# A change to a kernel

A Trainium2 kernel in raw Bass. Each change is traced through the code before it is run; then its result is given, and at the end why.

## The inputs

From the reference program:

~~~python
D_MODEL = 1024
BATCH = 1
SEQ = 512
DEPTH = 2
N_A_LAYERS = DEPTH // 2
N_B_LAYERS = DEPTH - N_A_LAYERS
PLE_DIM = 256
NORM_EPS = 1e-6
DN_HEADS = 8
DN_DK = 128
DN_DV = 128
DN_CONV = 4
DN_CHUNK = 64
DN_QK = DN_HEADS * DN_DK
DN_V = DN_HEADS * DN_DV
DN_IN = 2 * DN_QK + 2 * DN_V + 2 * DN_HEADS
DIL_CONFIGS = ((128, 1), (512, 4), (2048, 16))
N_ATT_GROUPS = len(DIL_CONFIGS)
HEAD_DIM = 128
Q_PER_GROUP = 4
KV_PER_GROUP = 2
Q_REP = Q_PER_GROUP // KV_PER_GROUP
ATT_BLOCK = 128
ALIBI_MAX = 8.0
Q_WIDTH = N_ATT_GROUPS * Q_PER_GROUP * HEAD_DIM
KV_WIDTH = N_ATT_GROUPS * 2 * KV_PER_GROUP * HEAD_DIM
ATT_OUT = Q_PER_GROUP * HEAD_DIM
MOE_GROUPS = 4
MOE_EXPERTS_PER_GROUP = 8
MOE_EXPERTS = MOE_GROUPS * MOE_EXPERTS_PER_GROUP
MOE_TOPK = 2
MOE_HIDDEN = 512
MOE_BLOCK = 128
kernel_name = 'yoco_deltanet_dilated_hmoe'
~~~

The reference program's inputs, by name, type and shape:

~~~text
x: float32 [1, 512, 1024]
p: float32 [2, 1, 512, 256]
a_norm: float32 [1, 1024]
a_w_in: float32 [1, 1024, 4112]
a_conv: float32 [1, 4, 3072]
a_A_log: float32 [1, 8]
a_dt_bias: float32 [1, 8]
a_o_norm: float32 [1, 128]
a_w_out: float32 [1, 1024, 1024]
kv_norm: float32 [1024]
w_kv: float32 [1024, 1536]
k_norm: float32 [3, 128]
b_norm: float32 [1, 1024]
b_w_q: float32 [1, 1024, 1536]
b_q_norm: float32 [1, 3, 128]
b_w_out: float32 [1, 512, 1024]
ffn_norm: float32 [2, 1024]
w_router_group: float32 [2, 1024, 4]
b_router_group: float32 [2, 4]
w_router_expert: float32 [2, 1024, 32]
b_router_expert: float32 [2, 32]
w1: float32 [2, 32, 1024, 512]
w3: float32 [2, 32, 1024, 512]
w2: float32 [2, 32, 512, 1024]
ple_norm: float32 [2, 1024]
w_ple_gate: float32 [2, 1024, 1024]
w_ple_proj: float32 [2, 256, 1024]
~~~

## The kernel

This version passes the check below. Parts that the changes do not touch are left out, as marked.

~~~python
from contextlib import ExitStack
import concourse.bass as bass
from concourse import mybir
import numpy as np
F32 = mybir.dt.float32
BF16 = mybir.dt.bfloat16
I32 = mybir.dt.int32
ACT = mybir.ActivationFunctionType
ALU = mybir.AluOpType
AX = mybir.AxisListType
P = 128
D = 1024
SEQ = 512
NT = SEQ // P
DC = D // P
HALF = 512
# ... lines 17 to 19 left out
CONV = 4
QKV = 3 * HEADS * DK
GROUPS, QPG, KVPG, HD = 3, 4, 2, 128
DILS, WINDOW = (1, 4, 16), 128
MG, ME = 4, 8
EXPERTS = MG * ME
PAIRS = EXPERTS // 2
FF = 512
FC = FF // P
SLOTS = 64
BIG = 1e30
# ... lines 31 to 33 left out
def wait(eng, sem, value):
    if isinstance(value, int) and value <= 0:
        return
    eng.wait_ge(sem, value)
class Chain:
    def __init__(self, eng, sem, start=0):
        self.eng, self.sem, self.n, self.start = eng, sem, 0, start
    def link(self, ins):
        self.n += 1
        ins.then_inc(self.sem, 1)
        self.eng.wait_ge(self.sem, self.start + self.n)
class Ring:
# ... lines 46 to 48 left out
    def load(self, sp, slot, dst, src):
        if self.free[slot]:
            sp.wait_ge(*self.free[slot])
        sp.dma_start(dst, src).then_inc(self.landed[slot], 16)
    def arrived(self, pe, slot, i=0):
        pe.wait_ge(self.landed[slot], (self.takes[slot] + 1 + i) * 16)
    def taken(self, slot, sem, value):
        self.takes[slot] += 1
        self.free[slot] = (sem, value)
# ... lines 58 to 65 left out
PIECES, SLOTS_IN_RING = 6, 10
TURN = 5
GATE = 0
LOGITS, ODD = MG + EXPERTS, 64
# ... lines 70 to 77 left out
def load_expert_pair(k, layer, pair, load):
    for m, (w, chunks) in enumerate(((k.w1, DC), (k.w3, DC), (k.w2, FC))):
        src = w[layer].rearrange("(q e) (p c) n -> q p e (c n)", e=2, c=chunks)
        for half in range(2):
            load(2 * m + half,
                 src[bass.ds(pair, 1), :, :, half * 2048:(half + 1) * 2048].rearrange("q p e x -> (q p) e x"))
def of_both(memory):
    return memory.rearrange("p (e x) -> p e x", e=2)
def prefetch_experts(sp, k, layer, slots=range(RING)):
    def load(m, src):
        if m in slots:
            k.R.load(sp, m, of_both(slot_memory(k, m)), src)
    load_expert_pair(k, layer, 0, load)
def prefetch_second(sp, k, layer, m, dead):
    def load(piece, src):
        if piece == m:
            sp.dma_start(of_both(slot_memory(k, piece_slot(1, m)[0])), src).then_inc(k.landed_more[m], 16)
    sp.wait_ge(*dead)
    load_expert_pair(k, layer, 1, load)
# ... lines 97 to 105 stand in the diff
        k.sem(f"{tag}_{name}") for name in
        ("ss", "ss_odd", "var", "std", "rstd", "xn", "xn_odd", "turned", "xnT", "xnT_odd"))
    return s
def norm_chunk(pe, s, c):
    pe.wait_ge(s.xnT_odd if c % 2 else s.xnT, c // 2 + 1)
def norm_scalar(act, k, s, gain, fresh=True, meanwhile=None, banks=DC):
# ... lines 112 to 115 left out
    for c in range(1, DC, 2):
        act.wait_ge(s.turned, c + 1)
        act.activation(k.xnT[:, c, :], k.bank[c % banks][:, :], ACT.Copy, scale=gain[:, c:c + 1]).then_inc(s.xnT_odd, 1)
def norm_scalar_rows(act, k, s, arrived=None, tiles=range(0, NT, 2)):
# ... lines 120 to 126 left out
    for t in range(1, NT, 2):
        act.activation(k.xn[:, t, :], k.H[:, t, :], ACT.Copy, scale=k.rstd[:, t:t + 1]).then_inc(s.xn_odd, 1)
def load_sqrt_table(act, k):
    act.activation(k.scrap[:, :], k.eps, ACT.Sqrt)
def norm_vector(dve, k, s, gain, fresh=True, banks=DC):
    if fresh:
        norm_vector_rows(dve, k, s)
    for c in range(0, DC, 2):
        dve.wait_ge(s.turned, c + 1)
        dve.tensor_scalar(k.xnT[:, c, :], k.bank[c % banks][:, :], gain[:, c:c + 1], None,
                          ALU.mult).then_inc(s.xnT, 1)
def norm_vector_rows(dve, k, s, arrived=None, tiles=range(1, NT, 2)):
# ... lines 139 to 145 left out
    dve.tensor_scalar(k.var[:, :], k.ss[:, :], 1.0 / D, EPS, ALU.mult, ALU.add).then_inc(s.var, 1)
# ... lines 147 to 156 left out
def variance(dve, k, s, by_scalar, by_vector):
    dve.wait_ge(s.ss_odd, by_vector)
    dve.wait_ge(s.ss, by_scalar)
    dve.tensor_scalar(k.var[:, :], k.ss[:, :], 1.0 / D, EPS, ALU.mult, ALU.add).then_inc(s.var, 1)
# ... lines 161 to 166 left out
def raw_chunk_scalar(act, k, s, c, gain, banks):
    act.wait_ge(s.turned, c + 1)
    act.activation(k.xnT[:, c, :], k.bank[c % banks][:, :], ACT.Copy, scale=gain[:, c:c + 1]).then_inc(s.xnT_odd, 1)
def raw_chunk_vector(dve, k, s, c, gain, banks):
    dve.wait_ge(s.turned, c + 1)
    dve.tensor_scalar(k.xnT[:, c, :], k.bank[c % banks][:, :], gain[:, c:c + 1], None, ALU.mult).then_inc(s.xnT, 1)
def turn_residual(pe, k, s, banks):
    for c in range(DC):
        if c >= banks:
            norm_chunk(pe, s, c - banks)
        for t in range(NT):
            last = pe.transpose(k.bank[c % banks][:, t * P:(t + 1) * P], k.H[:, t, c::DC], k.ident)
        last.then_inc(s.turned, 1)
# ... lines 180 to 189 left out
def gate_semaphores(k):
    g = norm_semaphores(k, "dg")
    g.x = [(k.sem(f"dg_x{t}"), 16) for t in range(NT)]
    (g.early, g.late, g.cb, g.ab, g.eb, g.shifted, g.es, g.ln, g.eA, g.glog, g.sums, g.eG, g.diff, g.steps,
     g.acts) = (
        k.sem(f"dg_{name}") for name in
# ... lines 196 to 198 left out
def gates_tensor(pe, k, g):
    pe.wait_ge(g.early, k.n_early)
# ... lines 201 to 208 left out
def gates_sums(pe, k, g):
# ... lines 210 to 212 left out
    pe.matmul(k.bank[3][:, NT * HEADS:2 * NT * HEADS], k.ones, glog, start=True, stop=True).then_inc(g.sums, 1)
def gates_scalar(act, k, g):
    norm_scalar_rows(act, k, g, g.x)
    act.wait_ge(g.early, k.n_early)
    norm_scalar(act, k, g, k.g_a, fresh=False)
    act.activation(k.consts_b[:, 0, :], k.ones, ACT.Copy).then_inc(g.cb, 1)
    act.activation(k.consts_b[:, 1, :], k.before, ACT.Copy).then_inc(g.cb, 1)
# ... lines 220 to 226 left out
    act.wait_ge(g.sums, 1)
# ... lines 228 to 233 left out
def gates_vector(dve, k, g):
    norm_vector_rows(dve, k, g, g.x)
    dve.wait_ge(g.early, k.n_early)
# ... lines 237 to 265 left out
FIRST_LEVEL = BLOCK.bit_length() - 1
# ... lines 267 to 269 left out
def load_half_head(k, h, what):
    half = k.R.flat(what).rearrange("p (b x) -> p b x", b=2)[:, h % 2, :]
    return half, k.w_heads[h, what]
def delta_semaphores(k):
    s = Net()
    (s.proj_qk, s.proj_vz, s.conv, s.conv_v, s.cstep, s.sil, s.sil_v, s.sil_z, s.sq, s.ssq, s.grow, s.gB,
     s.clip, s.ln, s.rn, s.qkn, s.grams, s.turned, s.dec, s.eg, s.kt, s.L, s.A, s.qg, s.vstep, s.zeroed,
     s.exported, s.blocks, s.init, s.inv, s.flipped, s.returned, s.C, s.tok, s.v_turned, s.X, s.Xs, s.Y, s.Vs,
     s.Z, s.Ts, s.W, s.nW, s.u, s.us, s.dS, s.St, s.o, s.osq, s.oss, s.ln_o, s.rn_o, s.og_step, s.og) = (
         k.sem(f"dn_{name}") for name in
# ... lines 280 to 284 left out
    s.qk_landed = [k.sem(f"dn_qk_landed{i}") for i in range(2)]
    s.vz_landed = [k.sem(f"dn_vz_landed{i}") for i in range(2)]
    s.inverse = [k.sem(f"dn_inverse{i}") for i in range(2)]
    return s
def invert_blocks(pool, k, s, g):
    part = slice(64 * g, 64 * (g + 1))
    L = k.Lb[part, :].rearrange("p (i j) -> p i j", i=BLOCK)
    T = k.Tb[part, :].rearrange("p (i j) -> p i j", i=BLOCK)
# ... lines 293 to 307 left out
def delta(k, loads, following):
    g = gate_semaphores(k)
    done, added = k.sem("dn_done"), k.sem("dn_added")
    s = delta_semaphores(k)
    R = k.R
    bank = k.bank
# ... lines 314 to 319 left out
    with nc_block(k) as block:
        @block.tensor
        def _(pe):
# ... lines 323 to 397 left out
            def recur(h, rest):
                T, V = k.T[:, h % 2, :, :], k.V[:, h % 2, :, :]
# ... lines 400 to 485 left out
        def _(dve):
            def conv(x, out, at, arrived, stepped, finished):
# ... lines 488 to 491 left out
                for n in range(1, CONV):
                    dve.wait_ge(s.cstep, stepped + n)
                    ins = dve.scalar_tensor_tensor(out[:, n:], x[:, 0:SEQ - n], tap(CONV - 1 - n), out[:, n:],
# ... lines 495 to 558 left out
            def recur(h):
                T, V = k.T[:, h % 2, :, :], k.V[:, h % 2, :, :]
                for l in range(JOINS):
# ... lines 562 to 567 left out
                    else:
                        dve.wait_ge(s.Z, h + 1)
                        even = blocks(T, FIRST_LEVEL, 0)
# ... lines 571 to 574 left out
                    odd = blocks(V, FIRST_LEVEL + l, 1)
# ... lines 576 to 608 left out
        def _(act):
# ... lines 610 to 673 left out
        def _(pool):
# ... lines 675 to 680 left out
        def _(sp):
            per = P // BLOCK
            def weights(h, what):
# ... lines 684 to 686 left out
                dst, src = load_half_head(k, h, what)
# ... lines 688 to 714 left out
            def w_out(n):
                sp.wait_ge(*((s.proj_qk, 2 * HEADS) if n == 0 else (s.proj_vz, 2 * HEADS)))
                sp.dma_start(R.flat(n).rearrange("p (h n) -> p h n", h=HEADS),
                             k.w_out[:, :, n * HALF:(n + 1) * HALF]).then_inc(R.landed[n], 16)
# ... lines 719 to 747 left out
def feature_semaphores(k, tag):
    s = norm_semaphores(k, tag)
    (s.proj, s.sq, s.sums, s.ln, s.rn, s.out, s.scaled, s.vproj, s.v, s.xh, s.xh_odd, s.xq) = (
        k.sem(f"{tag}_{name}") for name in
        ("proj", "sq", "sums", "ln", "rn", "out", "scaled", "vproj", "v", "xh", "xh_odd", "xq"))
    return s
def attend_semaphores(k):
    s = Net()
    (s.S, s.biased, s.peak, s.exp, s.inv, s.prob, s.turned, s.PTa, s.PTb, s.O, s.out, s.dist, s.w_out, s.done,
     s.added) = (
        k.sem(f"at_{name}") for name in
# ... lines 759 to 761 left out
def square(act, k, s, n, bank):
    act.wait_ge(s.proj, n + 1)
    if n >= 2:
        act.wait_ge(s.sums, n - 1)
    act.activation(k.sqr[:, n % 2, :], bank[:, :], ACT.Square).then_inc(s.sq, 1)
def root(act, k, s, n, bank):
    act.wait_ge(s.sums, n + 1)
# ... lines 769 to 781 left out
        out, bank, rnorm = in_residues(out), residues(bank[:, :]), residues(rnorm)
    else:
        bank = bank[:, :]
    dve.scalar_tensor_tensor(out, bank, gain, rnorm, ALU.mult, ALU.mult).then_inc(s.out, 1)
class Keys:
# ... lines 787 to 791 left out
    def units(self):
        return [(0, d) for d in range(NT)] + [(1, d) for d in range(NT)]
    def tensor(self, pe):
        k, s, bank = self.k, self.s, self.k.bank
        norm_tensor(pe, k, s)
        def sums(j):
# ... lines 798 to 800 left out
            pe.matmul(bank[4 + j % 2][:, :], k.ones, k.sqr[:, j % 2, :], start=True, stop=True).then_inc(s.sums, 1)
# ... lines 802 to 827 left out
    def scalar(self, act):
        k, s, bank = self.k, self.s, self.k.bank
        norm_scalar_rows(act, k, s)
        for c in range(1, DC, 2):
            act.wait_ge(s.turned, c + 1)
            act.activation(k.xhT[:, c, :], bank[c][:, :], ACT.Copy).then_inc(s.xh_odd, 1)
            act.wait_ge(s.xh_odd, c // 2 + 1)
            act.activation(k.xnT[:, c, :], k.xhT[:, c, :], ACT.Copy, scale=k.g_kv[:, c:c + 1]).then_inc(s.xnT_odd, 1)
# ... lines 836 to 840 left out
        act.wait_ge(s.xnT, DC // 2)
        for c in range(DC):
            act.activation(k.xhT[:, c, :], k.xhT[:, c, :], ACT.Copy, scale=k.g_b[:, c:c + 1]).then_inc(s.xq, 1)
    def vector(self, dve):
        k, s, bank = self.k, self.s, self.k.bank
        norm_vector_rows(dve, k, s)
        for c in range(0, DC, 2):
# ... lines 848 to 850 left out
            dve.tensor_scalar(k.xnT[:, c, :], k.xhT[:, c, :], k.g_kv[:, c:c + 1], None, ALU.mult).then_inc(s.xnT, 1)
# ... lines 852 to 861 left out
def attention(k, load_out, following):
    kv, q, s = feature_semaphores(k, "kf"), feature_semaphores(k, "qf"), attend_semaphores(k)
    keys = Keys(k, kv)
    bank, R = k.bank, k.R
# ... lines 866 to 879 left out
    with nc_block(k) as block:
        @block.tensor
        def _(pe):
            def sums(n):
                pe.wait_ge(q.sq, n + 1)
                wait(pe, q.ln, n)
                pe.matmul(bank[SUMS][:, :], k.ones, k.sqr[:, n % 2, :], start=True, stop=True).then_inc(q.sums, 1)
# ... lines 887 to 904 left out
            def output(out, u, chunks, first, last):
                t, n = place(u)
                w = R.flat(3).rearrange("p (h n) -> p h n", h=QPG)
                for c in chunks:
                    ins = pe.matmul(out[:, :], k.aoT[:, c, t * P:(t + 1) * P], w[:, c, n * HALF:(n + 1) * HALF],
                                    start=(c == first), stop=(c == last), skip_group_check=True)
                    if c == last:
                        ins.then_inc(s.done, 1)
# ... lines 913 to 947 left out
            for b in range(-2, NB):
# ... lines 949 to 955 left out
                else:
# ... lines 957 to 960 left out
                    if unit >= 2:
                        pe.wait_ge(s.added, unit - 1)
# ... lines 963 to 973 left out
            for u in range(2 * NT):
                if u in (3, 4):
                    pe.wait_ge(s.added, 2 * NT - 4 + u)
# ... lines 977 to 983 left out
        def _(dve):
# ... lines 985 to 1009 left out
            def add(out_bank, u, times):
# ... lines 1011 to 1013 left out
                if times > 2 * NT:
                    dve.wait_ge(s.added, u + 1)
                dve.tensor_tensor(out, out, out_bank[:, :], ALU.add).then_inc(s.added, 1)
# ... lines 1017 to 1039 left out
        def _(act):
# ... lines 1041 to 1050 left out
            for b in range(-2, NB):
                if b >= 0:
                    act.wait_ge(s.turned, b + 1)
                    wait(act, s.O, b)
                    act.activation(k.PTa, bank[TURNED][:, :], ACT.Copy).then_inc(s.PTa, 1)
# ... lines 1056 to 1059 left out
                if b >= 0:
                    act.wait_ge(s.O, b + 1)
                    act.activation(k.aoT[:, blocks[b][0], blocks[b][1]::4], bank[OUT][:, 0:P],
                                   ACT.Copy).then_inc(s.out, 1)
# ... lines 1064 to 1067 left out
        def _(sp):
            sp.wait_ge(kv.vproj, 2 * NT)
            load_out(sp, s.w_out, R.landed[5])
            following(sp, (s.biased, 2 * NB), (s.out, NB))
# ... lines 1072 to 1082 stand in the diff
        norm_chunk(pe, s, c)
# ... lines 1084 to 1095 stand in the diff
        for u in range(t):
            pe.matmul(out, k.ones_b, k.M[:, u, :], start=(u == 0), stop=False)
        pe.matmul(out, k.before_b, k.M[:, t, :], start=(t == 0), stop=True)
    out = k.bank[1][:, NT * EXPERTS:(NT + 1) * EXPERTS]
# ... lines 1100 to 1105 stand in the diff
        squares_scalar(act, k, s, t)
        raw_chunk_scalar(act, k, s, t + 1, gain, DC)
    deviation(act, k, s)
    for c in range(5, DC, 2):
        raw_chunk_scalar(act, k, s, c, gain, DC)
    act.wait_ge(s.rstd, 1)
    for t in range(1, NT, 2):
        act.activation(k.xn[:, t, :], k.H[:, t, :], ACT.Copy, scale=k.rstd[:, t:t + 1]).then_inc(s.xn_odd, 1)
    act.wait_ge(s.sums, 1)
    act.wait_ge(s.cleared, 1)
# ... lines 1116 to 1123 stand in the diff
    for t in range(1, NT, 2):
        squares_vector(dve, k, s, t)
        raw_chunk_vector(dve, k, s, t - 1, gain, DC)
    variance(dve, k, s, NT // 2, NT // 2)
    raw_chunk_vector(dve, k, s, 4, gain, DC)
    inverse_deviation(dve, k, s)
    raw_chunk_vector(dve, k, s, 6, gain, DC)
# ... lines 1131 to 1133 left out
    dve.wait_ge(s.sums, 1)
    odd = slice(ODD, ODD + LOGITS)
    dve.tensor_copy(k.by_expert[odd, :], k.bank[1][odd, :]).then_inc(s.odd, 1)
    ch = s.chain = Chain(dve, s.steps)
    places = k.place.rearrange("p (t s) -> p t s", t=NT)
    dve.tensor_copy(k.aux[:, :, :, 0:2], bcast(places, 2, PAIRS)).then_inc(s.places, 1)
# ... lines 1140 to 1172 left out
def route_pool(pool, k, s):
    pool.memset(k.by_expert[32:ODD, :], 0.0).then_inc(s.cleared, 1)
    pool.wait_ge(s.cleared, 1)
    pool.tensor_tensor(k.both[:, :], k.ident[:, 0:LOGITS], k.ident[:, ODD:ODD + LOGITS], ALU.add).then_inc(s.both, 1)
    pool.memset(k.xg[:, :], 0.0).then_inc(s.blank, 1)
def weigh_tokens(dve, k, s):
# ... lines 1179 to 1188 left out
    parts = k.aux[:, :, :, 2:8].rearrange("p t q (e s) -> p t q e s", e=2)
# ... lines 1190 to 1193 left out
    dve.tensor_tensor(parts[:, :, :, :, 2], weights, parts[:, :, :, :, 1], ALU.subtract).then_inc(s.parts, 1)
def count_passes(dve, k, s, layer):
# ... lines 1196 to 1200 left out
    dve.tensor_scalar(k.extra[:, layer:layer + 1], k.most_i[:, :], SLOTS.bit_length() - 1,
                      None, ALU.logical_shift_right).then_inc(s.extra, 1)
# ... lines 1203 to 1207 left out
def expert_semaphores(k, tag):
    s = Net()
    (s.slots, s.shift, s.ids, s.weighed, s.held, s.index, s.weight, s.weight_now, s.xg, s.xturned, s.xT, s.half0, s.half2,
     s.half4, s.h1, s.h3, s.silu, s.hidden, s.hidden_turned, s.hT, s.yps, s.y, s.hi, s.rest, s.mid, s.low, s.Sb,
     s.spread, s.added, s.fetching) = (
         k.sem(f"{tag}_{name}") for name in
# ... lines 1214 to 1217 left out
def build_slots(dve, k, s, pair, i, alone=False):
# ... lines 1219 to 1228 left out
def identify_tokens(pe, k, s, pair, i, alone=False):
# ... lines 1230 to 1233 left out
        last = pe.matmul(k.bank[4][:, 0:2], k.slot1h[:, t, :],
                         k.aux[:, t, bass.ds(pair, 1), 0:2].rearrange("p q s -> p (q s)"),
                         start=(t == 0), stop=(t == NT - 1))
# ... lines 1237 to 1239 left out
        last = pe.matmul(k.bank[5][:, 0:6], k.slot1h[:, t, :],
                         k.aux[:, t, bass.ds(pair, 1), 2:8].rearrange("p q s -> p (q s)"),
                         start=(t == 0), stop=(t == NT - 1))
    last.then_inc(s.weighed, 1)
def place_slots(dve, k, s, pair, i, alone=False):
# ... lines 1245 to 1251 left out
def weigh_slots(dve, k, s, pair, i):
    dve.wait_ge(s.weighed, i + 1)
    for e in range(2):
        half = slice(e * SLOTS, (e + 1) * SLOTS)
        last = dve.tensor_reduce(k.slot_weight[half, bass.ds(pair, 1)], k.bank[5][half, 3 * e:3 * e + 3], AX.X, ALU.add)
    last.then_inc(s.weight, 1)
def fetch_rows(pool, k, s, layer, i, alone=False):
# ... lines 1259 to 1262 left out
    pool.indirect_dma_start(
        out=k.xg[:, :], out_offset=None, in_=k.rows[layer][:, :],
        in_offset=bass.IndirectOffsetOnAxis(ap=k.index[:, 0:1], axis=0),
        bounds_check=SEQ - 1, oob_is_err=False).then_inc(s.xg, 16)
# ... lines 1267 to 1272 left out
        last = pe.transpose(k.bank[4 + half][:, c * P:(c + 1) * P], k.xg[:, 4 * half + c::DC], k.ident)
    last.then_inc(s.xturned, 1)
def evacuate_rows(dve, k, s, layer, i, half):
    dve.wait_ge(s.xturned, 2 * i + half + 1)
# ... lines 1277 to 1288 left out
def mark_tokens(dve, k, s, pair, i, alone=False):
# ... lines 1290 to 1295 left out
    dve.tensor_scalar(k.Sb[:, :], k.token[:, :], k.held[:, bass.ds(pair, 1)], None, ALU.is_equal).then_inc(s.Sb, 1)
def split_results(dve, k, s, i):
    for n in range(2):
        y, parts = halves_of(k, n)
        dve.wait_ge(s.hi, 2 * i + n + 1)
        dve.tensor_tensor(y, y, parts[0], ALU.subtract).then_inc(s.rest, 1)
    for n in range(2):
        y, parts = halves_of(k, n)
        dve.wait_ge(s.mid, 2 * i + n + 1)
        dve.tensor_tensor(parts[2], y, parts[1], ALU.subtract).then_inc(s.low, 1)
def add_results(dve, k, s, i, js):
    for j in js:
# ... lines 1308 to 1310 left out
        dve.tensor_tensor(out, out, k.bank[6 + j % 2][:, :], ALU.add).then_inc(s.added, 1)
def add_last(dve, k, s, i):
    for m in range(2 * NT):
# ... lines 1314 to 1316 left out
        dve.tensor_tensor(out, out, k.bank[m % 4][:, :], ALU.add).then_inc(s.added, 1)
def spread_last(pe, k, s, i):
    pe.wait_ge(s.Sb, i + 1)
    for m in range(2 * NT):
# ... lines 1321 to 1323 left out
        if m >= 4:
            pe.wait_ge(s.added, 8 * i + m - 3)
# ... lines 1326 to 1328 left out
def spread(pe, k, s, i, js, alone=False):
    for j in js:
# ... lines 1331 to 1334 left out
        if not alone or j >= 2:
            wait(pe, s.added, 8 * i + j - 1)
# ... lines 1337 to 1352 left out
        last = pe.transpose(k.bank[0][:, c * P:(c + 1) * P], k.h[:, c::FC], k.ident)
# ... lines 1354 to 1372 left out
def expert_scalar(act, k, s, i, alone=False):
    before = (lambda sem, value: None) if alone else (lambda sem, value: wait(act, sem, value))
# ... lines 1375 to 1378 left out
    act.activation(k.hT[:, :, :], k.bank[0][:, :].rearrange("p (c n) -> p c n", c=FC), ACT.Copy).then_inc(s.hT, 1)
# ... lines 1380 to 1382 left out
    for n in range(2):
        y, parts = halves_of(k, n)
        act.wait_ge(s.yps, 2 * i + n + 1)
        act.activation(y, k.bank[2 + n][:, :], ACT.Copy, scale=k.weight_now[:, 0:1]).then_inc(s.y, 1)
        act.wait_ge(s.y, 2 * i + n + 1)
        act.activation(parts[0], y, ACT.Copy).then_inc(s.hi, 1)
    for n in range(2):
        y, parts = halves_of(k, n)
        act.wait_ge(s.rest, 2 * i + n + 1)
        act.activation(parts[1], y, ACT.Copy).then_inc(s.mid, 1)
# ... lines 1393 to 1395 left out
def experts_tensor(pe, k, s, r, layer):
    R = k.R
    landed = landed_counts(k, layer)
    def pair(j, q, first=False, last=False):
        i = TURN * j + q
        memory = lambda m: slot_memory(k, piece_slot(q, m)[0])
        def arrived(m):
            slot, time = piece_slot(q, m)
            sem, base = landed[slot]
            pe.wait_ge(sem, j * (16 * TURN * PIECES // SLOTS_IN_RING) + (base + 16 * (time + 1)))
# ... lines 1406 to 1411 left out
        expert_up(pe, k, 0, 1, memory, k.bank[0], s.h1, arrived)
        if first:
            identify_tokens(pe, k, s, i + 1, i + 1)
# ... lines 1415 to 1420 stand in the diff
        if not first:
            spread(pe, k, s, i - 1, (2, 3))
        expert_up(pe, k, 1, 1, memory, k.bank[1], s.h3, arrived)
# ... lines 1424 to 1429 left out
            spread(pe, k, s, i - 1, (6, 7))
        if not last:
            turn_rows(pe, k, s, i + 1, 1)
# ... lines 1433 to 1440 stand in the diff
    for q in range(TURN):
        pair(0, q, first=(q == 0))
    with pe.Fori(1, turns) as j:
        for q in range(TURN):
            pair(j, q)
    pair(turns, 0, last=True)
    for slot in range(RING):
        R.takes[slot] += pieces_in_slot(slot)
        R.free[slot] = ended(s, SLOTS_IN_RING * (pieces_in_slot(slot) - 1) + slot)
def experts_vector(dve, k, s, r, layer):
    def pair(i, first=False, second_last=False, last=False):
# ... lines 1452 to 1478 left out
    pair(0, first=True)
# ... lines 1480 to 1488 left out
def experts_fetch(pool, k, s, r, layer):
    pool.wait_ge(r.stored, 16 * NT)
    pool.wait_ge(r.blank, 1)
# ... lines 1492 to 1494 left out
def ended(s, n):
    i, m = n // PIECES, n % PIECES
    return s.frees[m], (i + 1) * (2 if m == PIECES - 1 else 1)
def experts_loads(sp, k, s, r, layer):
    landed = [sem for sem, _ in landed_counts(k, layer)]
    def load_of(j, q, pieces=range(PIECES)):
        def load(m, src):
# ... lines 1502 to 1504 left out
            n = PIECES * q + m
            if j is not None and n >= SLOTS_IN_RING:
                sem, count = ended(s, n - SLOTS_IN_RING)
                sp.wait_ge(sem, j * (TURN * (2 if sem is s.yps else 1)) + count)
            elif j is not None:
                sem, count = ended(s, TURN * PIECES + n - SLOTS_IN_RING)
                sp.wait_ge(sem, (j - 1) * (TURN * (2 if sem is s.yps else 1)) + count)
            elif n >= SLOTS_IN_RING:
                sp.wait_ge(*ended(s, n - SLOTS_IN_RING))
# ... lines 1514 to 1523 stand in the diff
    with sp.Fori(1, PAIRS // TURN) as j:
        for q in range(TURN):
            load_expert_pair(k, layer, TURN * j + q, load_of(j, q))
    load_expert_pair(k, layer, PAIRS - 1, load_of(PAIRS // TURN, 0))
def more_semaphores(k, layer):
    s = expert_semaphores(k, f"my{layer}")
    s.landed, s.done, s.reloaded = (k.sem(f"my{layer}_{name}") for name in ("landed", "done", "reloaded"))
    return s
def more_experts(eng, k, s, r, layer, body, first=None, then=None):
    eng.wait_ge(r.extra, 1)
    extra = eng.value_load(k.extra[0:1, layer:layer + 1], min_val=0, max_val=SEQ // SLOTS - 1)
    with eng.If(extra > 0):
        if first:
            first()
        with eng.Fori(0, extra) as p:
            with eng.Fori(0, PAIRS) as pair:
                i = p * PAIRS + pair
                eng.wait_ge(s.done, i + 1)
                body(i, pair)
        if then:
            eng.wait_ge(s.done, extra * PAIRS + 1)
            then()
def more_tensor(pe, k, s, i, pair):
    identify_tokens(pe, k, s, pair, i, alone=True)
    identify_weights(pe, k, s, pair, i)
    turn_rows(pe, k, s, i, 0)
    turn_rows(pe, k, s, i, 1)
    pe.wait_ge(s.landed, (i + 1) * (16 * RING))
    pe.wait_ge(s.xT, 2 * i + 2)
    memory = lambda m: slot_memory(k, m)
    expert_up(pe, k, 0, 0, memory, k.bank[0], s.half0, None)
    expert_up(pe, k, 0, 1, memory, k.bank[0], s.h1, None)
    expert_up(pe, k, 1, 0, memory, k.bank[1], s.half2, None)
    expert_up(pe, k, 1, 1, memory, k.bank[1], s.h3, None)
    expert_turn(pe, k, s, i)
    expert_down(pe, k, s, i, memory, None, alone=True)
    spread(pe, k, s, i, range(NT), alone=True)
    spread(pe, k, s, i, range(NT, 2 * NT), alone=True)
def more_vector(dve, k, s, layer, i, pair):
    build_slots(dve, k, s, pair, i, alone=True)
    place_slots(dve, k, s, pair, i, alone=True)
    weigh_slots(dve, k, s, pair, i)
    evacuate_rows(dve, k, s, layer, i, 0)
    evacuate_rows(dve, k, s, layer, i, 1)
    mark_tokens(dve, k, s, pair, i, alone=True)
    hidden(dve, k, s, i)
    split_results(dve, k, s, i)
    add_results(dve, k, s, i, range(2 * NT))
    dve.wait_ge(s.shift, i + 1)
    dve.wait_ge(s.added, 8 * i + 8)
# ... lines 1574 to 1595 stand in the diff
        else:
            R.arrived(pe, GATE)
# ... lines 1598 to 1641 stand in the diff
    s.frees = (s.half0, s.h1, s.half2, s.h3, s.half4, s.yps)
    settled = [(s.added, 8 * (PAIRS - 1) + 2 * (t + 1)) for t in range(NT)]
    by_scalar, by_vector = (0, 1, 2), (3,)
    with nc_block(k) as block:
        @block.tensor
        def _(pe):
# ... lines 1648 to 1665 stand in the diff
            route_vector(dve, k, r, layer)
            experts_vector(dve, k, s, r, layer)
            dve.wait_ge(s.added, 8 * PAIRS)
            dve.sem_inc(m.done, 1)
            more_experts(dve, k, m, r, layer, lambda i, pair: more_vector(dve, k, m, layer, i, pair))
            dve.sem_inc(e.settled, 1)
# ... lines 1672 to 1677 left out
        def _(act):
            route_scalar(act, k, r, layer)
            experts_scalar(act, k, s)
            more_experts(act, k, m, r, layer, lambda i, pair: expert_scalar(act, k, m, i, alone=True),
                         then=lambda: act.activation(k.h[:, 0:1], k.eps, ACT.Sqrt))
            load_sqrt_table(act, k)
            for t in by_scalar:
                act.wait_ge(*settled[t])
# ... lines 1686 to 1689 left out
        def _(pool):
            route_pool(pool, k, r)
            experts_fetch(pool, k, s, r, layer)
            more_experts(pool, k, m, r, layer, lambda i, pair: fetch_rows(pool, k, m, layer, i, alone=True))
        @block.sync
        def _(sp):
# ... lines 1696 to 1706 stand in the diff
                         first=lambda: sp.wait_ge(*s.gate_landed),
                         then=lambda: sp.dma_start(*gate(k, layer, 1)).then_inc(m.reloaded, 16))
            if following:
                following(sp)
            else:
                for t in range(NT):
                    sp.wait_ge(e.sum, NT + t + 1)
# ... lines 1714 to 1717 left out
def host_distances():
    j = np.arange(P)
    dist = (4 * j[:, None] - np.arange(-3, SEQ)[None, :]).astype(np.float32)
    parts = [np.where((dist >= 0) & (dist <= WINDOW), dist, BIG)]
# ... lines 1722 to 1724 left out
    return np.concatenate(parts, axis=1).astype(np.float32)
# ... lines 1726 to 1742 left out
    return np.ascontiguousarray(np.broadcast_to(np.arange(SEQ, dtype=np.float32)[None, :] - ABSENT, (P, SEQ)))
# ... lines 1744 to 1748 left out
def build(nc, t, out):
    with ExitStack() as ctx:
# ... lines 1751 to 1753 left out
        def sb(name, shape, dt=F32):
            names.append(name)
            return scope[-1].enter_context(nc.sbuf_tensor(f"{name}_{len(names)}", shape, dt))
        names = []
        k.sems = []
        def sem(name):
            k.sems.append(nc.alloc_semaphore(name=name))
            return k.sems[-1]
        k.sem = sem
        k.bank = [ctx.enter_context(nc.psum_tensor(f"bank{i}", [P, HALF], F32)) for i in range(8)]
        k.w1, k.w3, k.w2, k.w_heads, k.p_t = (t[name] for name in ("w1", "w3", "w2", "w_heads", "p_t"))
        k.w_gate, k.w_proj, k.tokens = t["w_ple_gate"], t["w_ple_proj"], t["tokens"]
        k.out_t = out[0].rearrange("(t p) d -> p t d", p=P)
        k.ring = sb("ring", [P, RING, 4096])
        k.H = sb("H", [P, NT, D])
# ... lines 1769 to 1776 stand in the diff
        k.consts = sb("consts", [P, sum(n for _, n in CONSTS)])
        k.consts_b = sb("consts_b", [P, 2, P], BF16)
        ends = np.cumsum([n for _, n in CONSTS])
        k.ident, k.ones, k.iota, k.first, k.eps, k.place = (
            k.consts[:, int(end) - n:int(end)] for (_, n), end in zip(CONSTS, ends))
# ... lines 1782 to 1789 left out
        k.g_ple = sb("g_ple", [P, 2, DC])
        (k.ss, k.var, k.std, k.rstd) = (
            sb(name, [P, NT]) for name in
            ("ss", "var", "std", "rstd"))
        k.w_router = sb("w_router", [P, 2, DC, MG + EXPERTS])
# ... lines 1795 to 1800 stand in the diff
        def end_phase():
            nc.clear_and_free_semaphores(k.sems[kept:])
            nc.all_engine_barrier()
            del k.sems[kept:]
# ... lines 1805 to 1810 left out
        with phase():
# ... lines 1812 to 1822 left out
            early = [
# ... lines 1824 to 1844 left out
            def loads(sp, g, weights):
# ... lines 1846 to 1848 left out
                for dst, src in early:
                    sp.dma_start(dst, src).then_inc(g.early, 16)
                weights(0, 0)
                weights(1, 0)
                for dst, src in late:
                    sp.dma_start(dst, src).then_inc(g.late, 16)
# ... lines 1855 to 1862 left out
            k.vz = sb("vz", [P, 2, 2, SEQ])
            k.rnorm = sb("rnorm", [P, 3, SEQ])
# ... lines 1865 to 1869 left out
            by_head = shared[:, 0:11 * SEQ]
            part = lambda at, n: by_head[:, at * SEQ:(at + n) * SEQ]
# ... lines 1872 to 1874 left out
            k.cv = by_head[:, 6 * SEQ:9 * SEQ].rearrange("p (j n) -> p j n", j=3)
            k.dif, k.glogB = (four(part(at, 1)) for at in (9, 10))
            k.eGrow = k.rnorm[:, 2, :]
            k.C = part(4, 2).rearrange("p (l t n) -> p l t n", l=JOINS, t=NT)
# ... lines 1879 to 1884 stand in the diff
                prefetch_experts(sp, k, 0, (0, 1))
            delta(k, loads, prefetch_first)
            end_phase()
        def load_kv(sp):
            for w, slot in ((t["w_kv"], 3), (t["b_w_q"][0], 0)):
                for g in range(GROUPS):
                    k.R.load(sp, slot + g, k.R.flat(slot + g).rearrange("p (c n) -> p c n", c=DC),
                             w.rearrange("(p c) n -> p c n", c=DC)[:, :, g * HALF:(g + 1) * HALF])
        for layer in range(2):
            with phase():
# ... lines 1895 to 1898 left out
                k.y = sb("y", [P, D])
# ... lines 1900 to 1917 left out
                k.sg = sb("sg", [P, 2, HALF])
# ... lines 1919 to 1921 left out
                k.yp = sb("yp", [P, 2, D], BF16)
# ... lines 1923 to 1926 left out
            with phase():
                k.kT = k.ring3[:, 0, 0:3072].rearrange("p (h n) -> p h n", h=GROUPS * KVPG)
                k.V = k.ring3[:, 1, 0:3072].rearrange("p (g t n) -> p g t n", g=GROUPS, t=NT)
                k.qT = sb("qT", [P, GROUPS * QPG, SEQ])
                k.sqr = k.ring3[:, 0, 3072:].rearrange("p (j n) -> p j n", j=2)
                k.rnorm = k.ring3[:, 1, 3072:].rearrange("p (j n) -> p j n", j=2)
# ... lines 1933 to 1938 left out
                k.aoT = k.ring2[:, 0, 0:QPG * SEQ].rearrange("p (h n) -> p h n", h=QPG)
                k.PTa = k.ring2[:, 0, 4096 - SEQ:]
                k.sc = k.ring2[:, 0, QPG * SEQ:QPG * SEQ + 2 * NSCORE].rearrange("p (b n) -> p b n", b=2)
                def load_out(sp, w_out, dist):
                    sp.dma_start(k.dist, t["dist"]).then_inc(dist, 16)
# ... lines 1944 to 1949 stand in the diff
                    prefetch_second(sp, k, 1, 3, no_values)
                    prefetch_experts(sp, k, 1, (3,))
                attention(k, load_out, prefetch)
            end_phase()
_INS = ["x", "kv_norm", "w_kv", "b_norm", "b_w_q", "b_w_out", "a_norm", "a_A_log", "a_dt_bias", "a_o_norm",
        "a_w_out", "ffn_norm", "w1", "w3", "w2", "ple_norm", "w_ple_gate", "w_ple_proj"]
def kernel(**inputs):
    import numpy as _np
# ... lines 1958 to 1964 stand in the diff
    heads = w_in[:, :4 * HEADS * DK].reshape(P, DC, 4, HEADS, DK)
    data["w_heads"] = _np.ascontiguousarray(
# ... lines 1967 to 1987 left out
~~~

## The check

Each version is built for the chip and then run in the instruction-level simulator with its race detector on. The run must end, and the outputs must be finite and agree with the reference within bounds. A version can fail by a data race, a semaphore race, a deadlock, NaN or inf, wrong values, a read of memory that it has not written, or a refusal by the build. The simulator fills memory that was never written with NaN and refuses most reads of bytes that still belong to an earlier tile.

## Change 1, to the kernel above

~~~diff
--- before.py
+++ after.py
@@ -97,9 +97,9 @@
 def gate(k, layer, half):
     w = (k.ring3[:, 0, :], k.R.flat(GATE))[half].rearrange("p (c n) -> p c n", c=DC)
     return w, k.w_gate[layer].rearrange("(p c) n -> p c n", c=DC)[:, :, half * HALF:(half + 1) * HALF]
-def embedded(k, layer):
-    return [(k.pT[:, :, :], k.p_t[layer].rearrange("(p c) n -> p c n", c=2)),
-            (k.w_p, k.w_proj[layer].rearrange("(p c) n -> p (c n)", c=2))]
+def load_embedding(sp, k, layer):
+    sp.dma_start(k.pT[:, :, :], k.p_t[layer].rearrange("(p c) n -> p c n", c=2)).then_inc(k.p_landed, 16)
+    sp.dma_start(k.w_p, k.w_proj[layer].rearrange("(p c) n -> p (c n)", c=2)).then_inc(k.p_landed, 16)
 def norm_semaphores(k, tag):
     s = Net()
     (s.ss, s.ss_odd, s.var, s.std, s.rstd, s.xn, s.xn_odd, s.turned, s.xnT, s.xnT_odd) = (
@@ -1072,11 +1072,40 @@
 def route_semaphores(k, layer):
     s = norm_semaphores(k, f"rt{layer}")
     (s.stored, s.tokens, s.logits, s.gdiff, s.gexp, s.ediff, s.eexp, s.chosen, s.ranks, s.most, s.steps, s.places,
-     s.parts, s.extra, s.sums, s.cleared, s.both, s.even, s.odd, s.blank) = (
+     s.parts, s.extra, s.sums, s.cleared, s.both, s.even, s.odd, s.blank, s.product, s.staged, s.kept) = (
         k.sem(f"rt{layer}_{name}") for name in
         ("stored", "tokens", "logits", "gdiff", "gexp", "ediff", "eexp", "chosen", "ranks", "most", "steps", "places",
-         "parts", "extra", "sums", "cleared", "both", "even", "odd", "blank"))
+         "parts", "extra", "sums", "cleared", "both", "even", "odd", "blank", "product", "staged", "kept"))
     return s
+UNITS = 2 * NT
+def unit_of(j):
+    return j % NT, j // NT
+def staging(k, j):
+    return k.yp[:, j % 2, :].bitcast(F32)
+def project_embedding(pe, k, s, halves):
+    w = k.w_p.rearrange("p (c n) -> p c n", c=2)
+    for half in halves:
+        j, c = half // 2, half % 2
+        t, n = unit_of(j)
+        if half == 0:
+            pe.wait_ge(k.p_landed, 16 * 2 * (s.layer + 1))
+        if c == 0 and j >= 2:
+            pe.wait_ge(s.staged, j - 1)
+        ins = pe.matmul(k.bank[6 + j % 2][:, :], k.pT[:, c, t * P:(t + 1) * P], w[:, c, n * HALF:(n + 1) * HALF],
+                        start=(c == 0), stop=(c == 1))
+        if c == 1:
+            ins.then_inc(s.product, 1)
+def stage_embedding(act, k, s, units):
+    for j in units:
+        act.wait_ge(s.product, j + 1)
+        if j >= 2:
+            act.wait_ge(s.kept, 16 * (j - 1))
+        act.activation(staging(k, j), k.bank[6 + j % 2][:, :], ACT.Copy).then_inc(s.staged, 1)
+def keep_embedding(sp, k, s, units):
+    for j in units:
+        t, n = unit_of(j)
+        sp.wait_ge(s.staged, j + 1)
+        sp.dma_start(k.products[s.layer][:, t, n * HALF:(n + 1) * HALF], staging(k, j)).then_inc(s.kept, 16)
 def route_tensor(pe, k, s, layer):
     turn_residual(pe, k, s, DC)
     for c in range(DC):
@@ -1084,12 +1113,14 @@
         last = pe.matmul(k.bank[c % 2][c % 2 * ODD:c % 2 * ODD + LOGITS, :], k.w_router[:, layer, c, :], k.xnT[:, c, :],
                          start=(c < 2), stop=(c >= DC - 2), skip_group_check=True)
     last.then_inc(s.sums, 1)
+    project_embedding(pe, k, s, range(0, 1))
     pe.wait_ge(s.both, 1)
     pe.wait_ge(s.even, 1)
     pe.wait_ge(s.odd, 1)
     for t in range(NT):
         pe.matmul(k.bank[2 + t][:, 0:LOGITS], k.by_expert[0:ODD + LOGITS, t * P:(t + 1) * P], k.both[0:ODD + LOGITS, :],
                   start=True, stop=True).then_inc(s.logits, 1)
+    project_embedding(pe, k, s, range(1, 7))
     pe.wait_ge(s.chosen, 1)
     for t in range(NT):
         out = k.bank[1][:, t * EXPERTS:(t + 1) * EXPERTS]
@@ -1100,6 +1131,7 @@
     for u in range(NT):
         last = pe.matmul(out, k.ones_b, k.M[:, u, :], start=(u == 0), stop=(u == NT - 1))
     last.then_inc(s.ranks, 1)
+    project_embedding(pe, k, s, range(7, 8))
 def route_scalar(act, k, s, layer):
     gain = k.g_ffn[:, layer, :]
     for t in range(0, NT, 2):
@@ -1116,8 +1148,11 @@
     act.activation(k.by_expert[0:LOGITS, :], k.bank[0][0:LOGITS, :], ACT.Copy).then_inc(s.even, 1)
     act.wait_ge(s.gdiff, 1)
     act.activation(k.ge[:, :, :], k.gd[:, :, :], ACT.Exp).then_inc(s.gexp, 1)
+    stage_embedding(act, k, s, range(0, 3))
     act.wait_ge(s.ediff, 1)
     act.activation(k.e2[:, :], k.ed[:, :], ACT.Exp).then_inc(s.eexp, 1)
+    stage_embedding(act, k, s, range(3, UNITS))
+    act.wait_ge(s.kept, 16 * UNITS)
 def route_vector(dve, k, s, layer):
     lg, el, eq = k.lg, k.el, k.eq
     gain = k.g_ffn[:, layer, :]
@@ -1415,6 +1450,7 @@
             identify_weights(pe, k, s, i + 1, i + 1)
         if first:
             pe.wait_ge(r.extra, 1)
+            pe.wait_ge(r.staged, UNITS)
         else:
             spread(pe, k, s, i - 1, (0, 1))
         expert_up(pe, k, 1, 0, memory, k.bank[1], s.half2, arrived)
@@ -1433,8 +1469,10 @@
         expert_down(pe, k, s, i, memory, arrived)
     pe.wait_ge(r.places, 1)
     identify_tokens(pe, k, s, 0, 0)
+    project_embedding(pe, k, r, range(8, 13))
     pe.wait_ge(r.parts, 1)
     identify_weights(pe, k, s, 0, 0)
+    project_embedding(pe, k, r, range(13, 2 * UNITS))
     turn_rows(pe, k, s, 0, 0)
     turn_rows(pe, k, s, 0, 1)
     turns = PAIRS // TURN
@@ -1514,10 +1552,12 @@
             sp.dma_start(of_both(slot_memory(k, slot)), src).then_inc(landed[slot], 16)
         return load
     store_rows(sp, k, r, layer)
+    keep_embedding(sp, k, r, range(0, UNITS - 2))
     sp.wait_ge(r.stored, 16 * NT)
     sp.wait_ge(r.logits, 1)
     sp.wait_ge(s.xg, 16)
     load_expert_pair(k, layer, 1, load_of(None, 1, (0, 1)))
+    keep_embedding(sp, k, r, range(UNITS - 2, UNITS))
     load_expert_pair(k, layer, 1, load_of(None, 1, (4, 5)))
     for q in range(2, TURN):
         load_expert_pair(k, layer, q, load_of(None, q))
@@ -1574,22 +1614,13 @@
     dve.sem_inc(s.done, 1)
 def embed_semaphores(k, layer):
     s = norm_semaphores(k, f"pe{layer}")
-    (s.gate, s.sig, s.prod, s.sum, s.p, s.early, s.gates, s.settled) = (
-        k.sem(f"pe{layer}_{name}") for name in ("gate", "sig", "prod", "sum", "p", "early", "gates", "settled"))
+    (s.gate, s.sig, s.prod, s.sum, s.p, s.gates, s.settled) = (
+        k.sem(f"pe{layer}_{name}") for name in ("gate", "sig", "prod", "sum", "p", "gates", "settled"))
     return s
-def from_p(pe, k, j):
-    n, t = j // NT, j % NT
-    w = k.w_p.rearrange("p (c n) -> p c n", c=2)
-    for c in range(2):
-        last = pe.matmul(k.bank[4 + j % 4][:, :], k.pT[:, c, t * P:(t + 1) * P],
-                         w[:, c, n * HALF:(n + 1) * HALF], start=(c == 0), stop=(c == 1))
-    return last
 def embed_tensor(pe, k, s):
     R = k.R
     pe.wait_ge(s.settled, 1)
-    turn_residual(pe, k, s, 4)
-    norm_chunk(pe, s, DC - 4)
-    norm_chunk(pe, s, DC - 3)
+    turn_residual(pe, k, s, DC)
     for n in range(2):
         if n == 0:
             pe.wait_ge(s.gates, 16)
@@ -1598,44 +1629,40 @@
         w = (k.ring3[:, 0, :], R.flat(GATE))[n].rearrange("p (c n) -> p c n", c=DC)
         for t in range(NT):
             j = n * NT + t
-            if j >= 4:
-                pe.wait_ge(s.prod, j - 3)
             for c in range(DC):
-                if j < 4 and c == 0:
-                    norm_chunk(pe, s, (DC - 4 + j) % DC)
                 if j == 0:
                     norm_chunk(pe, s, c)
-                last = pe.matmul(k.bank[j % 4][:, :], k.xnT[:, c, t * P:(t + 1) * P], w[:, c, :],
+                last = pe.matmul(k.bank[j][:, :], k.xnT[:, c, t * P:(t + 1) * P], w[:, c, :],
                                  start=(c == 0), stop=(c == DC - 1))
-            if j >= 4:
-                last = from_p(pe, k, j)
             last.then_inc(s.gate, 1)
     R.taken(GATE, s.gate, 2 * NT)
 def embed_scalar(act, k, s, layer):
     for c in range(1, DC, 2):
-        raw_chunk_scalar(act, k, s, c, k.g_ple[:, layer, :], 4)
+        raw_chunk_scalar(act, k, s, c, k.g_ple[:, layer, :], DC)
     act.wait_ge(s.rstd, 1)
     for j in range(2 * NT):
         act.wait_ge(s.gate, j + 1)
         if j >= 2:
             act.wait_ge(s.sum, j - 1)
-        act.activation(k.sg[:, j % 2, :], k.bank[j % 4][:, :], ACT.Sigmoid,
+        act.activation(k.sg[:, j % 2, :], k.bank[j][:, :], ACT.Sigmoid,
                        scale=k.rstd[:, j % NT:j % NT + 1]).then_inc(s.sig, 1)
     if layer == 0:
         load_sqrt_table(act, k)
 def embed_vector(dve, k, s, layer):
     for c in range(0, DC, 2):
-        raw_chunk_vector(dve, k, s, c, k.g_ple[:, layer, :], 4)
+        raw_chunk_vector(dve, k, s, c, k.g_ple[:, layer, :], DC)
+    dve.wait_ge(s.p, 16)
     for j in range(2 * NT):
         n, t = j // NT, j % NT
         dve.wait_ge(s.sig, j + 1)
-        dve.tensor_tensor(k.sg[:, j % 2, :], k.sg[:, j % 2, :], k.bank[4 + j % 4][:, :],
+        dve.tensor_tensor(k.sg[:, j % 2, :], k.sg[:, j % 2, :], k.product[:, t, n * HALF:(n + 1) * HALF],
                           ALU.mult).then_inc(s.prod, 1)
         dve.wait_ge(s.prod, j + 1)
         out = k.H[:, t, n * HALF:(n + 1) * HALF]
         dve.tensor_tensor(out, out, k.sg[:, j % 2, :], ALU.add).then_inc(s.sum, 1)
 def feed_forward(k, layer, following):
     r = route_semaphores(k, layer)
+    r.layer = layer
     s = expert_semaphores(k, f"mx{layer}")
     m = more_semaphores(k, layer)
     e = embed_semaphores(k, layer)
@@ -1648,18 +1675,9 @@
             route_tensor(pe, k, r, layer)
             experts_tensor(pe, k, s, r, layer)
             s.gate_landed = (k.R.landed[GATE], (k.R.takes[GATE] + 1) * 16)
-            pe.wait_ge(e.p, 16 * 2)
-            from_p(pe, k, 0)
-            from_p(pe, k, 1)
             spread_last(pe, k, s, PAIRS - 1)
-            pe.wait_ge(s.added, 8 * (PAIRS - 1))
-            from_p(pe, k, 2)
-            from_p(pe, k, 3).then_inc(e.early, 1)
-            def again():
-                pe.wait_ge(m.reloaded, 16)
-                for j in range(4):
-                    from_p(pe, k, j)
-            more_experts(pe, k, m, r, layer, lambda i, pair: more_tensor(pe, k, m, i, pair), then=again)
+            more_experts(pe, k, m, r, layer, lambda i, pair: more_tensor(pe, k, m, i, pair),
+                         then=lambda: pe.wait_ge(m.reloaded, 16))
             embed_tensor(pe, k, e)
         @block.vector
         def _(dve):
@@ -1696,11 +1714,11 @@
             def more(slot, src):
                 sp.dma_start(of_both(slot_memory(k, slot)), src).then_inc(m.landed, 16)
             experts_loads(sp, k, s, r, layer)
-            sp.wait_ge(*ended(s, PAIRS * PIECES - 7))
-            for dst, src in embedded(k, layer):
-                sp.dma_start(dst, src).then_inc(e.p, 16)
             sp.wait_ge(*ended(s, PAIRS * PIECES - 8))
             sp.dma_start(*gate(k, layer, 0)).then_inc(e.gates, 16)
+            sp.wait_ge(*ended(s, PAIRS * PIECES - 7))
+            sp.wait_ge(r.kept, 16 * UNITS)
+            sp.dma_start(k.product, k.products[layer]).then_inc(e.p, 16)
             sp.wait_ge(*ended(s, (PAIRS - 1) * PIECES + GATE))
             sp.dma_start(*gate(k, layer, 1)).then_inc(k.R.landed[GATE], 16)
             more_experts(sp, k, m, r, layer, lambda i, pair: load_expert_pair(k, layer, pair, more),
@@ -1769,8 +1787,11 @@
         k.ring2 = sb("ring2", [P, 2, 4096])
         k.ring3 = sb("ring3", [P, 2, 4096])
         shared = k.ring3.rearrange("p a n -> p (a n)")
-        k.w_p = k.ring3[:, 1, 0:2048]
-        k.pT = k.ring3[:, 1, 2048:2048 + 2 * SEQ].rearrange("p (c n) -> p c n", c=2)
+        embedding = sb("embedding", [P, 3072])
+        k.w_p = embedding[:, 0:2048]
+        k.pT = embedding[:, 2048:].rearrange("p (c n) -> p c n", c=2)
+        k.product = k.ring3[:, 1, :].rearrange("p (t d) -> p t d", t=NT)
+        k.products = [nc.dram_tensor(f"products{layer}", (P, NT, D), F32, kind="Internal").ap() for layer in range(2)]
         k.xnT = k.ring2[:, 0, :].rearrange("p (c n) -> p c n", c=DC)
         k.xn = k.ring2[:, 1, :].rearrange("p (t d) -> p t d", t=NT)
         k.rows = [nc.dram_tensor(f"rows{layer}", (SEQ, D), F32, kind="Internal").ap() for layer in range(2)]
@@ -1795,6 +1816,7 @@
         k.b_router = sb("b_router", [P, 2, MG + EXPERTS])
         k.extra = sb("extra", [P, 2], I32)
         k.s_out = k.sem("stored")
+        k.p_landed = k.sem("p_landed")
         k.R = Ring(k.ring, [k.sem(f"landed{i}") for i in range(RING)])
         k.landed_more = [k.sem(f"landed_more{i}") for i in range(SLOTS_IN_RING - RING)]
         kept = len(k.sems)
@@ -1879,6 +1901,7 @@
             k.kb, k.kd, k.X, k.vb, k.us = (four(part(at, 1)) for at in (9, 10, 0, 1, 2))
             k.nWT, k.osq, k.og = (part(at, 1) for at in (3, 6, 7))
             def prefetch_first(sp, dead):
+                load_embedding(sp, k, 0)
                 prefetch_experts(sp, k, 0, (2, 3, 4, 5))
                 for m in (2, 3):
                     prefetch_second(sp, k, 0, m, dead)
@@ -1944,6 +1967,7 @@
                     sp.dma_start(k.R.flat(3).rearrange("p (h n) -> p h n", h=QPG),
                                  t["b_w_out"][0].rearrange("(h p) n -> p h n", p=P)).then_inc(w_out, 16)
                 def prefetch(sp, no_keys, no_values):
+                    load_embedding(sp, k, 1)
                     for slots in ((4,), (0, 1, 2), (5,)):
                         prefetch_experts(sp, k, 1, slots)
                     prefetch_second(sp, k, 1, 2, no_keys)
@@ -1958,7 +1982,7 @@
     import concourse.bacc as _bacc
     from concourse import mybir as _mybir
     from concourse.bass_utils import run_bass_kernel_spmd as _run
-    nc = _bacc.Bacc("TRN2", target_bir_lowering=False, num_devices=1)
+    nc = _bacc.Bacc("TRN2", target_bir_lowering=False, num_devices=1, dynamic_dma_scratch_size=2048)
     data = {name: _np.ascontiguousarray(inputs[name]) for name in _INS}
     data["p_t"] = _np.ascontiguousarray(_np.asarray(inputs["p"])[:, 0].transpose(0, 2, 1))
     w_in = _np.asarray(inputs["a_w_in"])[0]
~~~

### Trace

1. Hunks in order.
 - `load_embedding` replaces `embedded`: two DMAs into `k.pT` and `k.w_p`, each adding 16 to `k.p_landed`.
 - Route semaphores gain `product`, `staged`, `kept`.
 - New `project_embedding` (PE, banks 6 and 7), `stage_embedding` (ACT, bank 6/7 to `k.yp` viewed as F32) and `keep_embedding` (SP, `k.yp` to DRAM `k.products`).
 - `route_tensor`, `route_scalar`, `experts_tensor` and `experts_loads` call them in pieces. The first pair gains `pe.wait_ge(r.staged, UNITS)`.
 - `embed_*`: `from_p` is gone, the turn uses 8 banks, gate unit j uses bank j, and DVE multiplies by `k.product`.
 - `feed_forward`: early `from_p` calls go. The product load follows the gate load on SP, with `e.p` now 16.
 - Allocation: `embedding` is 3072 F32 words. `k.product` is all of `ring3[:, 1]`. DRAM `products` are added.
 - `prefetch_first` and `prefetch` load the embedding. DMA scratch becomes 2048.

2. Is `k.p_landed` sound? Layer 0 adds 32 during delta, and PE waits for 32. Layer 1 adds 32 during attention, and PE waits for 64. Each wait is for the full total issued so far. The phase end between layers has `nc.all_engine_barrier()`, so layer 1's overwrite of `pT` follows layer 0's reads. The semaphore is made before `kept = len(k.sems)`, so it is not cleared.

3. Shapes. `k.yp[:, j % 2, :]` is 1024 BF16 = 2048 bytes = 512 F32, one bank's width. `unit_of(5)` is (1, 1), and the write goes to `products[:, 1, 512:1024]`. The reader uses `j // NT` and `j % NT` in the same sense. The matmul is K=128, M=128, N=512 into one bank, ACT reads PSUM and DMA reads SBUF, all legal.

4. Banks 6 and 7 in the route. `turn_residual(pe, k, s, DC)` fills banks 0 to 7. The router loop calls `norm_chunk` for every c before half 0, so chunks 6 and 7 are already evacuated when bank 6 is written. Unit 2 rewrites bank 6 after `staged` >= 1, and unit 7 rewrites bank 7 after `staged` >= 6. The expert `spread` uses `6 + j % 2`, and its first use comes after the first pair's wait for `staged` = 8. The group split over halves 0 and 1 has only other banks' matmuls between. These orders hold.

5. Can the pieces deadlock? PE runs halves 0 to 7 around the routing; half 6 needs `staged` >= 2. ACT stages 0 to 2 after `gexp`, which DVE triggers from the logits; half 6 precedes `chosen` but units 0 and 1 are complete by then. ACT does `eexp` before unit 3. Half 10 needs `staged` 4, reached after `eexp` and product 4 (half 7). SP keeps units 0 to 5 before the `xg` wait; product 6 comes from half 11, after `identify_tokens(…, 0, 0)`, and nothing there waits for SP's later loads. Halves 13 to 15 wait for `parts`, whose exponent is done already. Units 6 and 7 are then kept after `xg` and two ring loads. No cycle appears in the printed lines.

6. Does `kept` protect the two staging slots? Unit j reuses the slot of unit j-2. ACT has `act.wait_ge(s.kept, 16 * (j - 1))`. For j=2 it waits for 16, meaning keep 0 has finished reading slot 0. SP issues keep 1 once `staged` >= 2, and ACT raises that with unit 1, before it waits for unit 2. SP never waits on `kept` between its DMAs. So keeps 0 and 1 are both in flight on one semaphore while ACT waits for 16.

7. Can keep 1 help meet the 16? The Trainium skill's DMA page says up to 16 engines each post their own +1, that completion is not FIFO per issuing engine, and that two DMAs in flight on one semaphore can let a wait for the earlier one pass early: one semaphore per in-flight slot is needed. Keep 0 may have posted 12 while keep 1 posted 4; ACT then overwrites slot 0 although keep 0 still reads it. A middle trip, j=4, waits 48 with keeps 0 to 3: keep 2 must be done, yet keep 3 may be in flight and contribute. The last, j=7, waits 96 while keep 6 may be in flight, though keep 6 is delayed behind `xg`. No other wait between them closes this: `product` comes from PE and says nothing of the DMAs.

8. Do other waits in this code take the same liberty? `r.stored` is waited at 16 * NT and `m.landed` at whole rounds, both totals. The input tiles have `dg_x{t}`, a semaphore each, and ring slots each have their own. The intermediate threshold on `kept` is therefore a new kind of wait here. The final waits of 128 by ACT and SP are totals and sound.

9. Remaining places. Expert writes into `yp`: ACT waits for `kept` 128 before `experts_scalar`. `k.product` fills slot 9's memory; `ended(s, 96 - 7)` is piece 89, slot 9, so the last readers are done. `e.p` = 16 guards DVE's read. The extra passes load slots of `ring` only.

10. Embedding with 8 banks: `settled` comes after all additions, and gate unit 0 waits every `norm_chunk`, so banks 0 to 7 are free for units 0 to 7. The removed `s.prod` wait guarded bank reuse that no longer happens.

11. Space: +12288 bytes per partition against 16384 - 2048 = 14336 freed, if the scratch was at its usual 16 KiB. Whether 2048 is enough for the indirect DMA is not shown.

12. Weighing: the matching, banks, and wait graph hold. The fault found is the intermediate wait on `kept`, met by increments of two unordered DMAs from j=2 on, in the first layer's routing. It should be reported as a semaphore race. The data overwrite of `yp` is its consequence. The remaining doubt is whether the simulator orders DMAs of one queue.

Verdict before the run: it fails with a semaphore race (chance of passing: 23 in 100).

### Result

The version failed with a semaphore race.

~~~text
SemaphoreRace: Activation (I-5606) waits for semaphore $144 rt0_kept >= 16, which can be met by SP (I-5865) (incremented it to 16) and also by SP (I-5867) (incremented it to 32): on hardware the wait may pass after either.
~~~

## Trying a fix

Steps 6 and 7 found it: `rt0_kept >= 16` is the wait of unit 2 in `stage_embedding`, and the two SP instructions, reaching 16 and 32, are keeps 0 and 1. Each staging slot needs its own semaphore, so that its next keep is issued only after that slot's wait.

~~~diff
--- before.py
+++ after.py
@@ -1073,12 +1073,16 @@
     s = norm_semaphores(k, f"rt{layer}")
     (s.stored, s.tokens, s.logits, s.gdiff, s.gexp, s.ediff, s.eexp, s.chosen, s.ranks, s.most, s.steps, s.places,
-     s.parts, s.extra, s.sums, s.cleared, s.both, s.even, s.odd, s.blank, s.product, s.staged, s.kept) = (
+     s.parts, s.extra, s.sums, s.cleared, s.both, s.even, s.odd, s.blank, s.product, s.staged, s.kept,
+     s.kept_odd) = (
         k.sem(f"rt{layer}_{name}") for name in
         ("stored", "tokens", "logits", "gdiff", "gexp", "ediff", "eexp", "chosen", "ranks", "most", "steps", "places",
-         "parts", "extra", "sums", "cleared", "both", "even", "odd", "blank", "product", "staged", "kept"))
+         "parts", "extra", "sums", "cleared", "both", "even", "odd", "blank", "product", "staged", "kept",
+         "kept_odd"))
     return s
 UNITS = 2 * NT
 def unit_of(j):
     return j % NT, j // NT
+def kept_of(s, j):
+    return s.kept_odd if j % 2 else s.kept
 def staging(k, j):
     return k.yp[:, j % 2, :].bitcast(F32)
@@ -1100,5 +1104,5 @@
         act.wait_ge(s.product, j + 1)
         if j >= 2:
-            act.wait_ge(s.kept, 16 * (j - 1))
+            act.wait_ge(kept_of(s, j), 16 * (j // 2))
         act.activation(staging(k, j), k.bank[6 + j % 2][:, :], ACT.Copy).then_inc(s.staged, 1)
 def keep_embedding(sp, k, s, units):
@@ -1106,5 +1110,5 @@
         t, n = unit_of(j)
         sp.wait_ge(s.staged, j + 1)
-        sp.dma_start(k.products[s.layer][:, t, n * HALF:(n + 1) * HALF], staging(k, j)).then_inc(s.kept, 16)
+        sp.dma_start(k.products[s.layer][:, t, n * HALF:(n + 1) * HALF], staging(k, j)).then_inc(kept_of(s, j), 16)
 def route_tensor(pe, k, s, layer):
     turn_residual(pe, k, s, DC)
@@ -1153,5 +1157,6 @@
     act.activation(k.e2[:, :], k.ed[:, :], ACT.Exp).then_inc(s.eexp, 1)
     stage_embedding(act, k, s, range(3, UNITS))
-    act.wait_ge(s.kept, 16 * UNITS)
+    for j in range(2):
+        act.wait_ge(kept_of(s, j), 16 * (UNITS // 2))
 def route_vector(dve, k, s, layer):
     lg, el, eq = k.lg, k.el, k.eq
@@ -1718,5 +1723,6 @@
             sp.dma_start(*gate(k, layer, 0)).then_inc(e.gates, 16)
             sp.wait_ge(*ended(s, PAIRS * PIECES - 7))
-            sp.wait_ge(r.kept, 16 * UNITS)
+            for j in range(2):
+                sp.wait_ge(kept_of(r, j), 16 * (UNITS // 2))
             sp.dma_start(k.product, k.products[layer]).then_inc(e.p, 16)
             sp.wait_ge(*ended(s, (PAIRS - 1) * PIECES + GATE))
~~~

Keep j + 2 is issued only after `staged` reaches j + 3, which ACT raises after its wait for keep j on the same semaphore. So no later keep can help meet that wait. Each semaphore ends at 64, and both final waits take that total. One more semaphore per layer should fit. The remaining risks are a fault that this one hid, such as the DMA scratch of 2048, and left-out lines around `k.yp`. Chance of passing: 84 in 100.

The patched version passed the check.

The run confirms the patch for the check; the patched version was not run on a chip. The patch cures the fault: the other slot's keep, which may be in flight during a slot's wait, now counts on another semaphore. The try's "so that its next keep is issued only after that slot's wait" credits the patch with an order that `staged` already gave before it; what changes is only which keeps a wait counts. It gives up no overlap, since two keeps may still be in flight, and costs one semaphore per layer. The cause's "needs its own semaphore" is one cure: SP could also wait between keeps. No other printed place calls for mending.

## Why change 1 failed

The deciding rule is on the Trainium skill's DMA page: DMAs in flight together on one semaphore can fill each other's count, since completion is not FIFO per issuing engine.

Before the change there was no such wait. The products stayed in PSUM, where `from_p` wrote them and DVE read them, and the two embedding loads were waited for by their total, `16 * 2`.

A chip could be harmed too: by that page the wait may pass while keep 0 is still moving data, and ACT would overwrite the bytes keep 0 reads.

The trace in hindsight. Both the verdict and the forecast were right. Steps 6 and 7 decided it and hold. Step 8's "a new kind of wait here" rests partly on left-out lines, `store_rows` among them; step 9 on the unprinted `halves_of` and `slot_memory`. The message settles step 12's doubt for this wait: the checker does not order the increments of keeps 0 and 1, two SP DMAs that SP issues without waiting on `kept` between them. The patched version keeps `dynamic_dma_scratch_size=2048`, so step 11's space doubt is settled for the build and the simulator only.

To carry over. When several DMAs share a semaphore, check for each intermediate wait whether a later DMA on it can be issued both before the wait has passed and before the DMAs that the wait counts have completed. If it can, the count does not show which DMA is done. One semaphore per slot does, where a slot's next DMA is issued only after the wait for its last one.
